# A change to a kernel

A Trainium2 kernel in Tile. Each change is traced through the code before it is run; then its result is given, and at the end why.

## The inputs

From the reference program:

~~~python
D_MODEL = 1024
BATCH = 1
SEQ = 512
DEPTH = 1
HEAD_DIM = 64
N_FOX_HEADS = 8
N_DIL_HEADS = 8
FOX_WIDTH = N_FOX_HEADS * HEAD_DIM
DIL_WIDTH = N_DIL_HEADS * HEAD_DIM
MIX_WIDTH = FOX_WIDTH + DIL_WIDTH
IN_WIDTH = 3 * FOX_WIDTH + N_FOX_HEADS + 3 * DIL_WIDTH
DILATION_PATTERNS = ((128, 1), (512, 4), (2048, 16))
Q_BLOCK = 128
RMS_EPS = 1e-6
NEG_INF = -1e30
PEER_HEADS = 8
PEER_NKEYS = 128
PEER_EXPERTS = PEER_NKEYS * PEER_NKEYS
PEER_TOPK = 16
PEER_QDIM = 256
PEER_HALF = PEER_QDIM // 2
PEER_CHUNK = 128
N_RET_HEADS = 8
RET_HEAD_DIM = D_MODEL // N_RET_HEADS
RET_WIDTH = N_RET_HEADS * RET_HEAD_DIM
RET_CHUNK = 128
ROPE_BASE = 10000.0
CONV_WIDTH = D_MODEL
CONV_GROUPS = 8
CONV_K = 3
FFN_HIDDEN = -(-8 * D_MODEL // (3 * 256)) * 256
EPS = 1e-6
N_MOD = 6
IN_SPLITS = [RET_WIDTH, RET_WIDTH, RET_WIDTH, RET_WIDTH,
             CONV_WIDTH, CONV_WIDTH, CONV_WIDTH,
             D_MODEL, D_MODEL]
IN_COLS = sum(IN_SPLITS)
_drawn_inputs = setup_inputs
def setup_inputs(seed=0):
    out = dict(first_inputs(seed))
    for name, value in second_inputs(seed + 1).items():
        if name != "x":
            out[name + "_2"] = value
    return out
def setup_inputs(seed=0):
    import zlib
    import numpy as np
    out = dict(_drawn_inputs(seed))
    spreads = {}
    factors = {'b_forget': 23.696,
     'ada_b_2': 3.128,
     'norm_mix_g_2': 8.0,
     'ret_w_out_2': 2.751,
     'norm_ffn_g_2': 64.0,
     'final_norm_g_2': 7.828}
    for name, (base, spread) in spreads.items():
        noise = np.random.default_rng([zlib.crc32(name.encode()), seed]).standard_normal(out[name].shape)
        drawn = base * np.exp(spread * noise) if base else spread * noise
        out[name] = __import__('jax').numpy.asarray(drawn.astype(out[name].dtype))
    for name, factor in factors.items():
        out[name] = (out[name] * factor).astype(out[name].dtype)
    return out
~~~

## The kernel

This version passes the check below. Parts that the changes do not touch are left out, as marked.

~~~python
from contextlib import ExitStack, contextmanager
import numpy as np
import concourse.bass as bass
import concourse.tile as tile
from concourse import mybir
from concourse._compat import with_exitstack
F32 = mybir.dt.float32
F32R = mybir.dt.float32r
BF16 = mybir.dt.bfloat16
I32 = mybir.dt.int32
U32 = mybir.dt.uint32
AF = mybir.ActivationFunctionType
OP = mybir.AluOpType
AX = mybir.AxisListType
T = 512
D = 1024
KD = 8
NTB = 4
NH = 8
HD = 64
HB = 22
NEXP = 16384
EPS = 1e-6
NEG = -1e30
LOW = -3.0e38
FP16 = mybir.dt.float16
ND = 3
GT = ND * 128
GSCALE = 2.0 ** 14
LEAD = 34
FAR = 20
NA = 5
LQ = (3,)
LU = (3,)
MT = 3
PACE = 1.0
ME = 8
MG = 1
GB = 8
VT = 3
NROW = 3
CAND = [(a, 16 // (a + 1)) for a in range(16)]
NCAND = sum(n for _, n in CAND)
def f32(ap):
    return ap.bitcast(F32)
def some(ap, s):
    return ap.rearrange("p (b t) -> p b t", t=128)[:, s]
ALL = slice(0, 4)
HALF = (slice(0, 2), slice(2, 4))
TAIL = (slice(0, 4, 3), slice(1, 3))
class Stats:
    def __init__(self, b):
        self.b = b
        self.ps = b.bank("at", "st")
        self.sum = b.tmp.tile([128, T], F32, tag="sum", bufs=1, name="sum")
        self.first = True
    def add(self, k, x, s=ALL):
        b, nc = self.b, self.b.nc
        sq = self.sum if k == 0 else b.tmp.tile([128, T], F32, tag="sq", bufs=2, name="sq")
        nc.scalar.activation(some(sq, s), some(x, s), AF.Square)
        if 0 < k < KD - 1:
            nc.vector.tensor_tensor(some(self.sum, s), some(self.sum, s), some(sq, s), OP.add)
        if k >= KD - 2:
            src = sq if k == KD - 1 else self.sum
            for tb in range(NTB)[s]:
                nc.tensor.matmul(self.ps[:, tb:tb + 1], lhsT=src[:, tb * 128:tb * 128 + 128], rhs=b.mean_w,
                                 start=self.first, stop=k == KD - 1, skip_group_check=True)
                self.first = False
    def mean(self, s=ALL):
        return self.ps[:, s]
class Builder:
    def __init__(self, ctx, tc, a, out):
        self.nc = tc.nc
        self.tc = tc
        self.a = a
        self.out = out
        ep = ctx.enter_context
        self.const = ep(tc.tile_pool(name="const", bufs=1))
        dram = ep(tc.tile_pool(name="dram", bufs=1, space=bass.MemoryType.DRAM))
        self.dr = {"negc": dram.tile([8, T], F32, name="negc_d"),
                   "gates": dram.tile([128, GT // 16, 128, 16], F32, name="gates_d"),
                   "gel": dram.tile([FAR, 128, GT], F32, name="gel_d")}
        self.big = ep(tc.tile_pool(name="big", bufs=1))
        self.w = ep(tc.tile_pool(name="w", bufs=3))
    @contextmanager
    def phase(self, name, slots, t2, banks, small=2):
        self.nt2, self.banks = t2, banks
        with ExitStack() as s:
            if slots:
                self.act = s.enter_context(self.tc.tile_pool(name="act" + name, bufs=slots, reuse_waits="tile"))
            self.tmp = s.enter_context(self.tc.tile_pool(name="tmp" + name, bufs=2, reuse_waits="tile"))
            self.small = s.enter_context(self.tc.tile_pool(name="small" + name, bufs=small, reuse_waits="tile"))
            self.psp = s.enter_context(self.tc.tile_pool(name="ps" + name, bufs=1, space=bass.MemoryType.PSUM, reuse_waits="tile"))
            yield
    def bank(self, tag, name, shape=(128, 512)):
        return self.psp.tile(list(shape), F32, tag=tag, bufs=self.banks[tag], name=name)
    def slot(self, shape, dt, name):
        return self.act.tile(shape, dt, tag="slot", name=name)
    def mm(self, name="mm"):
        return self.bank("mm", name)
    def t2(self, name, dt=F32, shape=(128, 512)):
        return self.tmp.tile(list(shape), dt, tag="t2", bufs=self.nt2, name=name)
    def wload(self, src, shape, low=None, to=None):
        nc = self.nc
        ws = self.w.tile(shape, F32, tag="ws", bufs=4, name="ws")
        nc.sync.dma_start(ws, src)
        wh, wl = to or (self.w.tile(shape, F32R, tag=n, bufs=3, name=n) for n in ("wh", "wl"))
        nc.scalar.activation(wh, ws, AF.Copy)
        (low or nc.vector).tensor_tensor(wl, ws, f32(wh), OP.subtract)
        return wh, wl
    def mm3(self, out, wh, wl, xh, xl, first, last):
        mm = self.nc.tensor.matmul
        mm(out, lhsT=wh, rhs=xh, start=first, stop=False)
        mm(out, lhsT=wh, rhs=xl, start=False, stop=False)
        mm(out, lhsT=wl, rhs=xh, start=False, stop=last)
    def proj_chunk(self, out, src, xh, xl, nk=KD, per=None, low=None):
        per = per or nk
        for k0 in range(0, nk, per):
            n = min(per, nk - k0)
            wh, wl = self.wload(src[:, k0:k0 + n, :], [128, n, 128], low)
            for k in range(n):
                self.mm3(out, wh[:, k], wl[:, k], xh[:, k0 + k], xl[:, k0 + k],
                         k0 + k == 0, k0 + k == nk - 1)
    def proj_nat(self, dst, src, xh, xl, copy, tags, tbs=range(NTB)):
        mm = self.nc.tensor.matmul
        acc = [self.bank(t, "nat") for t in tags]
        for b in range(4):
            wh, wl = self.wload(src[b], [128, 2, 512])
            for tb, o in zip(tbs, acc):
                t = slice(tb * 128, tb * 128 + 128)
                for j in range(2):
                    k = 2 * b + j
                    mm(o, lhsT=xh[:, k, t], rhs=wh[:, j], start=k == 0, stop=False)
                    mm(o, lhsT=xh[:, k, t], rhs=wl[:, j], start=False, stop=False)
                    mm(o, lhsT=xl[:, k, t], rhs=wh[:, j], start=False, stop=k == KD - 1)
            if b < 3:
                yield
        for tb, o in zip(tbs, acc):
            copy(tb, dst[:, tb], o)
        yield
    def split(self, hi, lo, src):
        self.nc.scalar.activation(hi, src, AF.Copy)
        self.nc.vector.tensor_tensor(lo, src, f32(hi), OP.subtract)
    def rsqrt(self, ms, name, eps=EPS):
        nc = self.nc
        v, w, y, t = (self.small.tile(list(ms.shape), F32, name=f"{name}{i}") for i in range(4))
        nc.vector.tensor_scalar(v, ms, float(eps), None, op0=OP.add)
        nc.vector.tensor_scalar(t.bitcast(I32), v.bitcast(I32), 1, None, op0=OP.logical_shift_right)
        nc.vector.tensor_scalar(y.bitcast(I32), t.bitcast(I32), -1.0, float(0x5F3759DF), op0=OP.mult, op1=OP.add)
        nc.vector.tensor_scalar(w, v, -0.5, None, op0=OP.mult)
        for _ in range(3):
            nc.vector.tensor_tensor(t, y, y, OP.mult)
            nc.vector.tensor_tensor(t, t, w, OP.mult)
            nc.vector.scalar_tensor_tensor(y, t, 1.5, y, op0=OP.add, op1=OP.mult)
        return y
    def spread(self, r, p=None):
        n = r.shape[1]
        if p is None:
            p = self.bank("at", "spread", (128, 4, 128))
        for i in range(n):
            self.nc.tensor.transpose(p[:, i], r[:, i:i + 1].to_broadcast([128, 128]), self.ident)
        return p[:, :n]
    def consts(self):
        nc, a, c = self.nc, self.a, self.const
        self.hT = self.big.tile([128, KD, T], F32, name="hT")
        self.xh = self.big.tile([128, KD, T], F32R, name="xh")
        self.xl = self.big.tile([128, KD, T], F32R, name="xl")
        self.xt = self.big.tile([128, D], F32, name="xt")
        self.mean_w = c.tile([128, 1], F32, name="mean_w")
        nc.vector.memset(self.mean_w, 1.0 / D)
        self.vec = c.tile([128, a["vecs"].shape[1]], F32, name="vec")
        nc.scalar.dma_start(self.vec, a["vecs"])
        self.ones1 = c.tile([128, 1], F32, name="ones1")
        nc.vector.memset(self.ones1, 1.0)
        o = self.a["vec_off"]
        self.v = {n: self.vec[:, o[n]:o[n] + w] for n, w in self.a["vec_w"].items()}
    def consts2(self):
        nc, a, c = self.nc, self.a, self.const
        self.ident = c.tile([128, 128], F32, name="ident")
        nc.sync.dma_start(self.ident, a["k_ident"])
        tri = c.tile([128, 128], F32, name="tri")
        nc.sync.dma_start(tri, a["k_tri"])
        self.bf = c.tile([8, 1], F32, name="bf")
        nc.sync.dma_start(self.bf, a["b_forget"])
        self.identb = c.tile([128, 128], BF16, name="identb")
        nc.vector.tensor_copy(self.identb, self.ident)
        self.tri = c.tile([128, 128], BF16, name="trib")
        nc.vector.tensor_copy(self.tri, tri)
    def ada(self, j):
        nc, a = self.nc, self.a
        if j == 0:
            self.cs = self.const.tile([128, KD], F32, name="cs")
            nc.scalar.activation(self.cs, self.v["c"], AF.Silu)
            self.mod = self.const.tile([128, 48], F32, name="mod")
        acc = self.tmp.tile([128, D], F32, tag="fa", bufs=2, name="ada")
        for k in range(KD):
            w = self.w.tile([128, D], F32, tag="ws", bufs=4, name="ws")
            nc.sync.dma_start(w, a["ada_w"][j, k])
            f = self.cs[:, k:k + 1]
            if k == 0:
                nc.scalar.activation(acc, w, AF.Copy, scale=f)
            elif k < NA:
                nc.vector.scalar_tensor_tensor(acc, w, f, acc, op0=OP.mult, op1=OP.add)
            else:
                nc.scalar.activation(w, w, AF.Copy, scale=f)
                nc.gpsimd.tensor_tensor(acc, acc, w, OP.add)
        p = self.bank("pt", "adaps")
        for m in range(8):
            nc.tensor.matmul(p[:, m:m + 1], lhsT=acc[:, m * 128:m * 128 + 128], rhs=self.ones1,
                             start=True, stop=True)
        nc.vector.tensor_tensor(self.mod[:, j * 8:j * 8 + 8], p[:, 0:8],
                                self.v["ada_b"][:, j * 8:j * 8 + 8], OP.add)
        if j == 5:
            self.gs = self.const.tile([128, 16], F32, name="gs")
            for i, (g, sc) in enumerate((("norm_mix_g", 1), ("norm_ffn_g", 4))):
                nc.vector.scalar_tensor_tensor(self.gs[:, i * 8:i * 8 + 8], self.mod[:, sc * 8:sc * 8 + 8], 1.0,
                                               self.v[g], op0=OP.add, op1=OP.mult)
    def norm_split(self, s, g, r, shift=None, each=None, p=None):
        nc = self.nc
        rs = self.spread(r, p)
        for k in range(KD):
            xh, xl = some(self.xh[:, k], s), some(self.xl[:, k], s)
            y = some(self.t2("y"), slice(0, r.shape[1]))
            nc.vector.scalar_tensor_tensor(y, some(self.hT[:, k], s), g[:, k:k + 1], rs, op0=OP.mult, op1=OP.mult)
            if shift is not None:
# ... lines 226 to 232 left out
            if shift is None or k % 2:
                (nc.gpsimd if k % 2 else nc.vector).tensor_tensor(xl, y, f32(xh), OP.subtract)
            if each:
                each(k, y)
    def proj_halves(self, outs, srcs, mid):
        w = [self.wload(i, [128, KD, 128], self.nc.gpsimd) for i in srcs]
        for h in range(2):
            if h:
                mid()
            t = slice(256 * h, 256 * h + 256)
            for o, (wh, wl) in zip(outs, w):
                for k in range(KD):
                    self.mm3(o[:, t], wh[:, k], wl[:, k], self.xh[:, k, t], self.xl[:, k, t], k == 0, k == KD - 1)
    def attention(self):
# ... lines 247 to 252 left out
        r = self.const.tile([128, NTB], F32, name="r1")
# ... lines 254 to 257 left out
        for b in range(4):
# ... lines 259 to 263 left out
            if b == 3:
                self.consts2()
                for k in range(KD):
                    st.add(k, self.hT[:, k])
                nc.vector.tensor_copy(r, self.rsqrt(st.mean(), "n1"))
            next(half[0])
        for _ in range(2):
            next(half[1])
        self.norm_split(ALL, g, r)
        for _ in half[1]:
            pass
        mh = self.slot([128, KD, T], F32R, "mixh")
        ml = self.slot([128, KD, T], F32R, "mixl")
        qk = self.qk(0)
        p = self.mm("fg")
        self.proj_chunk(p, a["w_in_t"][16], xh, xl)
        self.forget(p)
        for c in range(8):
            ahead = self.qk(c + 1) if c < 7 else None
            self.heads(c, *qk, v, mh, ml)
            qk = ahead
            if 1 <= c <= 6:
                self.ada(c - 1)
        self.half1 = self.const.tile([128, 2], F32, name="half1")
        def after(h, st):
            r = self.rsqrt(st.mean(HALF[h]), "n2")
            if h == 0:
                self.norm_split(HALF[0], self.v["norm2_g"], r)
            else:
                nc.vector.tensor_copy(self.half1, r)
        self.resid(a["w_out"], mh, ml, ("mm", "mm"), after)
    def qk(self, c):
        nc, a, xh, xl = self.nc, self.a, self.xh, self.xl
        kind = c // 4
        ks, qh, ql = ([self.tmp.tile([128, T], F32R, tag=f"{n}{i}", name=n) for i in range(2)]
                      for n in ("ks", "qh", "ql"))
        p = self.mm("q")
        self.proj_chunk(p, a["w_in_t"][8 * kind + c % 4], xh, xl)
        for i in range(2):
            u = p[64 * i:64 * i + 64]
            nc.gpsimd.memset(f32(ql[i][64:128]), 0.0)
            nc.scalar.activation(qh[i][0:64], u, AF.Copy, scale=HD ** -0.5)
            nc.scalar.activation(qh[i][64:128], u, AF.Copy, scale=HD ** -0.5)
            nc.vector.scalar_tensor_tensor(ql[i][0:64], u, HD ** -0.5, f32(qh[i][0:64]),
                                           op0=OP.mult, op1=OP.subtract)
        p = self.mm("k")
        self.proj_chunk(p, a["w_in_t"][8 * kind + 4 + c % 4], xh, xl)
        for i in range(2):
            u = p[64 * i:64 * i + 64]
            nc.scalar.activation(ks[i][0:64], u, AF.Copy)
            nc.vector.tensor_tensor(ks[i][64:128], u, f32(ks[i][0:64]), OP.subtract)
        return ks, qh, ql
    def heads(self, c, ks, qh, ql, v, mh, ml):
        nc, a = self.nc, self.a
        fox = c < 4
        den = self.small.tile([128, NTB, 2], F32, name="den")
        o = self.bank("o", "o", (128, NTB, 2, HD))
        bias = []
        for i in range(2):
            h = 2 * (c % 4) + i
            b = self.tmp.tile([128, T], F32, tag="bias", bufs=3, name="bias")
            if fox:
                nc.sync.dma_start(b, self.dr["negc"][h].partition_broadcast(128))
            else:
                nc.sync.dma_start(b, a["k_dil"][:, h])
            bias.append(b)
        for tb in range(NTB):
            n = 128 * (tb + 1)
            w = max(n, 256)
            t = slice(tb * 128, n)
            for i in range(2):
                s = self.bank("at", "s")
                nc.tensor.matmul(s[:, :w], lhsT=qh[i][:, t], rhs=ks[i][:, :w], start=True, stop=False)
                nc.tensor.matmul(s[:, :w], lhsT=ql[i][:, t], rhs=ks[i][:, :w], start=False, stop=not fox)
                if fox:
                    nc.tensor.matmul(s[:, t], lhsT=self.identb, rhs=self.tri, start=False, stop=True)
                b = bias[i][:, :n] if fox else bias[i][:, 512 - n:]
                e = self.tmp.tile([128, T], F32, tag="e", bufs=4, name="e")
                m = self.small.tile([128, 1], F32, tag="m", bufs=4, name="m")
                nc.vector.tensor_tensor_reduce(e[:, :n], s[:, :n], b, scale=-1.0, scalar=3.0e38,
                                               op0=OP.add, op1=OP.min, accum_out=m)
                nc.scalar.activation(e[:, :n], e[:, :n], AF.Exp, bias=m, scale=-1.0, accum_out=den[:, tb, i:i + 1])
                pt = self.bank("pt", "pt", (128, 4, 128))
                for sb in range(tb + 1):
                    nc.tensor.transpose(pt[:, sb], e[:, sb * 128:sb * 128 + 128], self.ident)
                pts = self.tmp.tile([128, 4, 128], F32, tag="pts", bufs=3, name="pts")
                if i:
                    nc.vector.tensor_copy(pts[:, :tb + 1], pt[:, :tb + 1])
                else:
                    nc.scalar.activation(pts[:, :tb + 1], pt[:, :tb + 1], AF.Copy)
                for sb in range(tb + 1):
                    nc.tensor.matmul(o[:, tb, i], lhsT=pts[:, sb],
                                     rhs=v[:, sb, (2 * c + i) * HD:(2 * c + i + 1) * HD],
                                     start=sb == 0, stop=sb == tb)
        rd = self.small.tile([128, NTB, 2], F32, name="rd")
        nc.vector.reciprocal(rd, den)
        mix = self.tmp.tile([128, NTB, 2, HD], F32, tag="mix", bufs=1, name="mix")
        nc.vector.tensor_tensor(mix, o, rd[:, :, :, None].to_broadcast([128, NTB, 2, HD]), OP.mult)
        p = self.bank("pt", "mt")
        for tb in range(NTB):
            nc.tensor.transpose(p[:, tb * 128:tb * 128 + 128], mix[:, tb].rearrange("p i d -> p (i d)"), self.ident)
        self.split(mh[:, c], ml[:, c], p)
    def resid(self, w, xh, xl, tags, after, gate=None):
        nc = self.nc
        st = Stats(self)
        def add(m, p, t, s):
            h = self.hT[:, m, t]
            if gate is None:
                nc.vector.tensor_tensor(h, p[:, t], h, OP.add)
            else:
                nc.vector.scalar_tensor_tensor(h, p[:, t], gate[:, m:m + 1], h, op0=OP.mult, op1=OP.add)
            st.add(m, self.hT[:, m], s)
        n = KD - len(tags)
        for m in range(n):
            p = self.mm("res")
            self.proj_chunk(p, w[m], xh, xl)
            add(m, p, slice(0, T), ALL)
        keep = self.slot([128, KD - n, 2, KD, 128], F32R, "wlast")
        ws = [self.wload(w[m], [128, KD, 128], to=(keep[:, m - n, 0], keep[:, m - n, 1])) for m in range(n, KD)]
        ps = [self.bank(t, "res") for t in tags]
        for h in range(2):
            t = slice(256 * h, 256 * h + 256)
            for m in range(n, KD):
                p, (wh, wl) = ps[m - n], ws[m - n]
                for k in range(KD):
                    self.mm3(p[:, t], wh[:, k], wl[:, k], xh[:, k, t], xl[:, k, t], k == 0, k == KD - 1)
                add(m, p, t, HALF[h])
            after(h, st)
    def forget(self, p):
        nc = self.nc
        f1, f2 = (self.tmp.tile([8, 2, T], F32, tag="fa", bufs=2, name="fg") for _ in range(2))
        z, m, e, u = f1[:, 0], f1[:, 1], f2[:, 0], f2[:, 1]
        nc.vector.tensor_scalar(z, p[0:8], self.bf, None, op0=OP.add)
        nc.vector.scalar_tensor_tensor(m, z, -1.0, z, op0=OP.mult, op1=OP.min)
        nc.scalar.activation(e, m, AF.Exp)
        nc.vector.tensor_scalar(u, e, 1.0, None, op0=OP.add)
        nc.vector.tensor_scalar(m, u, 1.0, None, op0=OP.subtract)
        nc.vector.tensor_tensor(e, e, m, OP.subtract)
        nc.vector.reciprocal(m, u)
        nc.vector.tensor_tensor(e, e, m, OP.mult)
        nc.scalar.activation(m, u, AF.Ln)
        nc.vector.tensor_tensor(e, e, m, OP.add)
        nc.vector.scalar_tensor_tensor(e, z, 0.0, e, op0=OP.min, op1=OP.subtract)
        nc.vector.memset(z, 1.0)
        nc.vector.tensor_tensor_scan(u, z, e, 0.0, op0=OP.mult, op1=OP.add)
        nc.vector.tensor_scalar(z, u, -1.0, None, op0=OP.mult)
        nc.scalar.dma_start(self.dr["negc"], z)
    def queries(self):
        nc, a = self.nc, self.a
        xh, xl = self.xh, self.xl
        xp = {}
        def xt(k, y):
            if k % 4 == 0:
                xp[0] = self.bank("at", "xt")
            nc.tensor.transpose(xp[0][:, k % 4 * 128:k % 4 * 128 + 128], y[:, 1], self.ident)
            if k % 4 == 3:
                nc.scalar.activation(self.xt[:, k // 4 * 512:k // 4 * 512 + 512], xp[0], AF.Copy)
        self.ef = self.big2.tile([128, NTB, 8, 16], F32, name="ef")
        self.g = self.big2.tile([128, NTB, 8, 16], F32, name="g")
        pend = None
        for c in range(16):
            if c % 4 == 0:
                tv = self.small.tile([128, 4, NTB, 16], F32, name="tv")
                ti = self.small.tile([128, 4, NTB, 16], U32, name="ti")
            if c == 0:
                ps = [self.mm("q") for _ in range(3)]
                self.proj_halves(ps, [a["wq"][i] for i in range(3)],
                                 lambda: self.norm_split(HALF[1], self.v["norm2_g"], self.half1, each=xt))
            if c < 3:
                p = ps[c]
            else:
                p = self.mm("q")
                self.proj_chunk(p, a["wq"][c], xh, xl, low=nc.vector if c % 4 in LQ else nc.gpsimd)
            q = self.t2("qc")
            nc.scalar.activation(q, p, AF.Copy)
            sk = self.tmp.tile([128, 128], F32, tag="sk", bufs=3, name="sk")
            nc.sync.dma_start(sk, a["subkeys"][c])
            s = self.bank("at", "sp", (128, 4, 128))
            for tb in range(NTB):
                nc.tensor.matmul(s[:, tb], lhsT=q[:, tb * 128:tb * 128 + 128], rhs=sk,
                                 start=True, stop=True)
            sc = self.tmp.tile([128, 4, 128], F32, tag="sc", bufs=3, name="sc")
            nc.scalar.activation(sc, s, AF.Copy)
            for tb in range(NTB):
                self.top16(sc[:, tb], tv[:, c % 4, tb], ti[:, c % 4, tb])
            self.more(nc.vector if c % 4 in LU else nc.gpsimd)
            if pend is not None:
                next(pend, None)
            if c % 4 == 3:
                pend = self.level2(c // 4, tv, ti)
        for _ in pend:
            for _ in range(MT):
                self.more(nc.gpsimd)
    def level2(self, grp, tv, ti):
        nc = self.nc
        tf = self.small.tile([128, 4, NTB, 16], F32, name="tf")
        nc.scalar.activation(tf, ti, AF.Copy)
        v = tv.rearrange("p (h q) t k -> p h q t k", q=2)
        x = tf.rearrange("p (h q) t k -> p h q t k", q=2)
        x1 = self.small.tile([128, 2, NTB, 16], F32, name="x1")
        nc.scalar.activation(x1, x[:, :, 0], AF.Copy, scale=128.0)
        cand = self.small.tile([128, 2, NTB, NCAND], F32, name="cand")
        cidx = self.small.tile([128, 2, NTB, NCAND], F32, name="cidx")
        o = 0
        for i, n in CAND:
            sh = [128, 2, NTB, n]
            nc.vector.tensor_tensor(cand[:, :, :, o:o + n], v[:, :, 1, :, 0:n],
                                    v[:, :, 0, :, i:i + 1].to_broadcast(sh), OP.add)
            nc.gpsimd.tensor_tensor(cidx[:, :, :, o:o + n], x[:, :, 1, :, 0:n],
                                    x1[:, :, :, i:i + 1].to_broadcast(sh), OP.add)
            o += n
        yield
        cv = self.small.tile([128, 2, NTB, 16], F32, name="cv")
        ci = self.small.tile([128, 2, NTB, 16], U32, name="ci")
        cf = self.small.tile([128, 2, NTB, 16], FP16, name="cf")
        for h in range(2):
            for tb in range(NTB):
                self.top16(cand[:, h, tb], cv[:, h, tb], ci[:, h, tb])
            nc.scalar.activation(cf[:, h], ci[:, h], AF.Copy)
        e = self.small.tile([128, 2, NTB, 16], F32, name="ex")
        nc.vector.tensor_tensor(e, cv, cv[:, :, :, 0:1].to_broadcast([128, 2, NTB, 16]), OP.subtract)
        nc.scalar.activation(e, e, AF.Exp)
        yield
        for h in range(2):
            for tb in range(NTB):
                oh = self.tmp.tile([128, NCAND, 16], FP16, tag="oh", bufs=3, name="oh")
                nc.vector.tensor_tensor(oh, self.iotac, cf[:, h, tb, None, :].to_broadcast([128, NCAND, 16]),
                                        OP.is_equal)
                ov = self.tmp.tile([128, NCAND, 16], F32, tag="ov", bufs=2, name="ov")
                (nc.vector if grp == 3 and tb % 2 else nc.gpsimd).tensor_tensor(ov, oh, cidx[:, h, tb, :, None].to_broadcast([128, NCAND, 16]), OP.mult)
                nc.vector.tensor_reduce(self.ef[:, tb, 2 * grp + h], ov.rearrange("p c k -> p k c"),
                                        axis=AX.X, op=OP.add)
            if h == 0:
                yield
        z = self.small.tile([128, 2, NTB], F32, name="z")
        nc.vector.tensor_reduce(z, e, axis=AX.X, op=OP.add)
        nc.vector.reciprocal(z, z)
        nc.vector.tensor_tensor(self.g[:, :, 2 * grp:2 * grp + 2].rearrange("p t h k -> p h t k"), e,
                                z[:, :, :, None].to_broadcast([128, 2, NTB, 16]), OP.mult)
    def top16(self, s, v, i):
        nc = self.nc
        n = s.shape[-1]
        nc.vector.max(v[:, 0:8], s)
        nc.vector.max_index(i[:, 0:8], v[:, 0:8], s)
        r = self.small.tile([128, 128], F32, tag="rest", bufs=2, name="rest")
        nc.vector.match_replace(r[:, :n], v[:, 0:8], s, LOW)
        nc.vector.max(v[:, 8:16], r[:, :n])
        nc.vector.max_index(i[:, 8:16], v[:, 8:16], r[:, :n])
    def gates(self):
        nc = self.nc
        eu = self.small.tile([128, NTB, 128], U32, bufs=1, name="eu")
        nc.vector.tensor_copy(eu, self.ef.rearrange("p t h k -> p t (h k)"))
        self.eidx = self.big2.tile([128, 128], U32, name="eidx")
        nc.vector.tensor_copy(self.eidx, eu[:, NTB - 1])
        self.gt = self.big2.tile([128, 128], F32, name="gt")
        nc.vector.tensor_copy(self.gt, self.g[:, NTB - 1].rearrange("p h k -> p (h k)"))
        iu = self.small.tile([128, 2, ND, 128], U32, bufs=1, name="iu")
        nc.vector.tensor_scalar(iu[:, 0], eu[:, :ND], 7, None, op0=OP.logical_shift_right)
        nc.vector.tensor_scalar(iu[:, 1], eu[:, :ND], 127, None, op0=OP.bitwise_and)
        iff = self.small.tile([128, 2, ND, 128], F32, bufs=1, name="iff")
        nc.vector.tensor_copy(iff, iu)
        iT = [self.small.tile([128, GT], FP16, bufs=1, name=f"iT{j}") for j in range(2)]
        gT = [self.small.tile([128, GT], FP16, bufs=1, name=f"gT{j}") for j in range(2)]
        for j in range(3):
            p = self.bank("at", "it")
            for tb in range(ND):
                src = iff[:, j, tb] if j < 2 else self.g[:, tb].rearrange("p h k -> p (h k)")
                nc.tensor.transpose(p[:, tb * 128:tb * 128 + 128], src, self.ident)
            if j < 2:
                nc.scalar.activation(iT[j], p[:, :GT], AF.Copy)
            else:
                nc.scalar.activation(gT[0], p[:, :GT], AF.Copy, scale=GSCALE)
                nc.vector.scalar_tensor_tensor(gT[1], p[:, :GT], GSCALE, gT[0], op0=OP.mult, op1=OP.subtract)
        for c in range(GT // 16):
            gs = self.tmp.tile([128, 128, 16], F32, tag="gs", bufs=2, name="gst")
            for q in range(2):
                t0 = 16 * c + 8 * q
                o = [self.tmp.tile([128, 128, 8], FP16, tag=f"o{j}", name=f"o{j}") for j in range(4)]
                def bc(x):
                    return x[:, None, t0:t0 + 8].to_broadcast([128, 128, 8])
                nc.vector.tensor_tensor(o[0], self.iota8, bc(iT[0]), OP.is_equal)
                nc.vector.tensor_tensor(o[1], self.iota8, bc(iT[1]), OP.is_equal)
                nc.vector.tensor_tensor(o[2], o[1], bc(gT[0]), OP.mult)
                nc.gpsimd.tensor_tensor(o[3], o[1], bc(gT[1]), OP.mult)
                for w in range(2):
                    p = self.bank("g", "gp", (128, 4, 128))
                    for t in range(4):
                        i = 4 * w + t
                        nc.tensor.matmul(p[:, t], lhsT=o[0][:, :, i], rhs=o[2][:, :, i], start=True, stop=False)
                        nc.tensor.matmul(p[:, t], lhsT=o[0][:, :, i], rhs=o[3][:, :, i], start=False, stop=True)
                    nc.scalar.activation(gs[:, :, 8 * q + 4 * w:8 * q + 4 * w + 4],
                                         p.rearrange("p t i -> p i t"), AF.Copy, scale=1.0 / GSCALE)
            nc.sync.dma_start(self.gd[:, c], gs)
            if c % MG == 0:
                self.more()
    def more(self, low=None):
        i = self.un
        if i - FAR >= min(128, self.vn + LEAD):
            return
        self.un += 1
        j = i - FAR if i >= FAR else 128 - FAR + i
        h = self.gel.tile([128, GT], F32, tag="gel", bufs=LEAD, name="gel")
        if i < 128:
            self.upart(j, h, low)
        if i < FAR:
            self.nc.sync.dma_start(self.dr["gel"][i], h)
            return
        if i >= 128:
            self.nc.sync.dma_start(h, self.dr["gel"][i - 128])
        self.hid[j] = h
    def upart(self, j, h, low):
        nc = self.nc
        wh, wl = self.wload(self.a["u_blk"][j], [128, KD, 128], low)
        p = self.pu.tile([128, GT], F32, tag="u", bufs=2, name="up")
        for k in range(KD):
            self.mm3(p, wh[:, k], wl[:, k], self.xh[:, k, :GT], self.xl[:, k, :GT], k == 0, k == KD - 1)
        nc.scalar.activation(h, p, AF.Gelu)
    def vprep(self, j, low):
        nc = self.nc
        if j % GB == 0:
            self.gr = self.tmp.tile([128, GT // 16, GB, 16], F32, tag="gr", bufs=2, name="gr")
            nc.sync.dma_start(self.gr, self.gd[:, :, j:j + GB, :])
        w = self.hid.pop(j)
        wv = w.rearrange("p (c t) -> p c t", t=16)
        nc.vector.tensor_tensor(wv, wv, self.gr[:, :, j % GB], OP.mult)
        ah = self.tmp.tile([128, GT], F32R, tag="ah", bufs=VT, name="ah")
        al = self.tmp.tile([128, GT], F32R, tag="al", bufs=VT, name="al")
        self.split(ah, al, w)
        vh, vl = self.wload(self.a["v_blk"][j], [128, D], low)
        return j, ah, al, vh, vl
    def vmul(self, tb, q, j, ah, al, vh, vl):
        mm = self.nc.tensor.matmul
        t = slice(tb * 128, tb * 128 + 128)
        d = slice(q * 512, q * 512 + 512)
        o = self.oacc[2 * tb + q]
        mm(o, lhsT=ah[:, t], rhs=vh[:, d], start=j == 0, stop=False)
        mm(o, lhsT=ah[:, t], rhs=vl[:, d], start=False, stop=False)
        mm(o, lhsT=al[:, t], rhs=vh[:, d], start=False, stop=j == 127)
    def row(self, table, j):
        u = self.tmp.tile([128, D], F32, tag="row", bufs=NROW, name="row")
        self.nc.gpsimd.indirect_dma_start(out=u, out_offset=None, in_=self.a[table],
                                          in_offset=bass.IndirectOffsetOnAxis(ap=self.eidx[:, j:j + 1], axis=0))
        return u
    def gather_step(self, i):
        nc = self.nc
        if i == 0:
            self.hg = self.small.tile([128, 128], F32, bufs=1, name="hg")
            self.wg = self.small.tile([128, 128], F32, bufs=1, name="wg")
            self.acc = self.tmp.tile([128, D], F32, tag="acc", bufs=1, name="acc")
        if i < 128:
            u = self.row("peer_u", i)
            scr = self.tmp.tile([128, D], BF16, tag="scr", bufs=1, name="scr")
            nc.vector.tensor_tensor_reduce(scr, u, self.xt, scale=1.0, scalar=0.0,
                                           op0=OP.mult, op1=OP.add, accum_out=self.hg[:, i:i + 1])
            return
        j = i - 128
        if j == 0:
            nc.scalar.activation(self.wg, self.hg, AF.Gelu)
            nc.vector.tensor_tensor(self.wg, self.wg, self.gt, OP.mult)
        u = self.row("peer_v", j)
        if j == 0:
            nc.vector.tensor_scalar(self.acc, u, self.wg[:, 0:1], None, op0=OP.mult)
        else:
            nc.vector.scalar_tensor_tensor(self.acc, u, self.wg[:, j:j + 1], self.acc, op0=OP.mult, op1=OP.add)
    def back(self, tb, q, src):
        nc = self.nc
        p = self.pu.tile([128, 4, 128], F32, tag="u", bufs=2, name="bk")
        for j in range(4):
            nc.tensor.transpose(p[:, j], src[:, j * 128:j * 128 + 128], self.ident)
        h = self.hT[:, 4 * q:4 * q + 4, tb * 128:tb * 128 + 128]
        nc.vector.tensor_tensor(h, p, h, OP.add)
        sq = self.tmp.tile([128, 4, 128], F32, tag="row", bufs=NROW, name="sqt")
        nc.scalar.activation(sq, h, AF.Square)
        for j in range(4):
            k = 4 * q + j
            nc.tensor.matmul(self.st4[:, tb], lhsT=sq[:, j], rhs=self.gw[:, k], start=k == 0, stop=k == 7)
    def between(self, s, p):
        nc = self.nc
        v = self.small.tile([128, 2, 2], F32, name="v4")
        nc.vector.tensor_scalar(v[:, 0], self.st4[:, s, 0], EPS, None, op0=OP.add)
        nc.vector.scalar_tensor_tensor(v[:, 1], v[:, 0], EPS, self.st4[:, s, 1], op0=OP.mult, op1=OP.add)
        r = self.rsqrt(v, "n3", 0.0)
        nc.vector.tensor_copy(self.r1[:, s], r[:, 0])
        if p is None:
            nc.vector.tensor_copy(self.half1, r[:, 1])
        else:
            self.norm_split(s, self.gg, r[:, 1], self.mod[:, 0:8], p=p)
    def peer(self):
        nc, tc = self.nc, self.tc
        self.hid = {}
        self.un = self.vn = 0
        with ExitStack() as s:
            self.gd = self.dr["gates"]
            self.big2 = s.enter_context(tc.tile_pool(name="big2", bufs=1, reuse_waits="tile"))
            self.gel = s.enter_context(tc.tile_pool(name="gel", bufs=1, reuse_waits="tile"))
            self.pu = s.enter_context(tc.tile_pool(name="pu", bufs=1, space=bass.MemoryType.PSUM, reuse_waits="tile"))
            with self.phase("q", 0, 4, {"mm": 3, "at": 3}):
                self.iotac = self.small.tile([128, NCAND, 16], FP16, bufs=1, name="iotac")
                nc.gpsimd.iota(self.iotac, pattern=[[1, NCAND], [0, 16]], base=0, channel_multiplier=0,
                               allow_small_or_imprecise_dtypes=True)
                self.queries()
            with self.phase("g", 0, 1, {"at": 2, "g": 4}):
                self.iota8 = self.small.tile([128, 128, 8], FP16, bufs=1, name="iota8")
                nc.gpsimd.iota(self.iota8, pattern=[[1, 128], [0, 8]], base=0, channel_multiplier=0,
                               allow_small_or_imprecise_dtypes=True)
                self.gates()
            with self.phase("e", 0, 2, {"acc": 6}):
                self.oacc = [self.bank("acc", f"oacc{i}") for i in range(6)]
                last = []
                for _ in range(ME):
                    self.more(nc.gpsimd)
                done, spent, total = 0, 0, 256 - self.un
                with tc.manual_schedule(engines={mybir.EngineType.Pool}):
                    for j in range(128):
                        ahead = min(128, self.un)
                        self.more(nc.gpsimd)
                        ahead = min(128, self.un) - ahead
                        x = self.vprep(j, None if ahead else nc.gpsimd)
                        if j < 128 - VT:
                            for i in range(6):
                                self.vmul(i // 2, i % 2, *x)
                        else:
                            last.append(x)
                        self.vn = j + 1
                        spent += 1 + ahead
                        while done < (256 if j == 127 else min(256, 256 * PACE * spent / total)):
                            self.gather_step(done)
                            done += 1
                self.gw = self.small.tile([128, KD, 2], F32, bufs=1, name="gw")
# ... lines 693 to 696 left out
                self.gg = self.const.tile([128, KD], F32, name="gg")
                nc.vector.tensor_tensor(self.gg, gf, self.gs[:, 0:8], OP.mult)
                self.r1 = self.const.tile([128, NTB], F32, name="rn")
                for tb in range(ND):
                    for q in range(2):
                        for x in last:
                            self.vmul(tb, q, *x)
                        o = self.tmp.tile([128, 512], F32, tag="row", bufs=NROW, name="oev")
# ... lines 705 to 729 left out
        for dst, turn, add in ((self.sin, 0.0, 0.0), (self.cos, 0.25, np.pi / 2)):
# ... lines 731 to 789 left out
        def after(h, st):
            r = self.rsqrt(st.mean(HALF[h]), "n4")
            if h == 0:
                self.norm_split(HALF[0], self.gs[:, 8:16], r, self.mod[:, 24:32])
            else:
                nc.vector.tensor_copy(self.half1, r)
# ... lines 796 to 821 left out
        def add(m, p, t, s):
            h = self.hT[:, m, t]
            nc.vector.scalar_tensor_tensor(h, p[:, t], self.mod[:, 40 + m:41 + m], h, op0=OP.mult, op1=OP.add)
            st.add(m, self.hT[:, m], s)
# ... lines 826 to 851 left out
    def ret_head(self, h, xh, xl, v, zh, zl):
        nc, a = self.nc, self.a
        qk = []
        for sec in range(2):
# ... lines 856 to 860 left out
            q = self.tmp.tile([128, T], F32, tag="rq", bufs=3, name="rq")
# ... lines 862 to 865 left out
        dec = self.tmp.tile([128, T], F32, tag="dec", name="dec")
        nc.sync.dma_start(dec, a["k_decay"][h])
        sc = self.tmp.tile([128, 1280], F32, tag="rsc", bufs=1, name="rsc")
# ... lines 869 to 880 left out
        st = self.small.tile([128, 4, 6], F32, name="st")
        mv = self.small.tile([128, 4, 2], F32, name="mv")
# ... lines 883 to 899 left out
    def conv_chunk(self, m, xh, xl, ch, cl):
# ... lines 901 to 907 left out
        u = self.tmp.tile([128, T + 2], F32, tag="u", name="uu")
# ... lines 909 to 921 left out
def body(ctx, tc, a, out):
    b = Builder(ctx, tc, a, out)
    b.consts()
    with b.phase("a", 3, 2, {"at": 2, "mm": 2, "o": 2, "pt": 2}):
        b.attention()
    b.peer()
    with b.phase("s", 5, 3, {"at": 2, "pt": 1, "o": 1, "mm": 4}):
        b.mixer()
    with b.phase("f", 6, 5, {"at": 2, "mm": 4}):
        b.ffn()
def cols(w):
    k, n = w.shape
    return np.ascontiguousarray(w.reshape(k // 128, 128, n // 128, 128).transpose(2, 1, 0, 3))
def rows(w):
    n = w.shape[1]
    return np.ascontiguousarray(w.reshape(4, 2, 128, n // 512, 512).transpose(3, 0, 2, 1, 4))
def part(v):
    return np.ascontiguousarray(v.reshape(-1, 128).T)
def layout(x):
# ... lines 941 to 944 left out
    t = [w[:, 0:1024], w[:, 1544:2568], w[:, 1536:1664]]
    f["w_in_t"] = cols(np.concatenate(t, axis=1))
    f["w_in_v"] = rows(np.concatenate([w[:, 1024:1536], w[:, 2568:3080]], axis=1))
    f["b_forget"] = np.ascontiguousarray(i["b_forget"].reshape(8, 1))
    f["w_out"] = cols(i["w_out"][0])
# ... lines 950 to 967 left out
    vec = {"norm1_g": part(i["norm1_g"]), "norm2_g": part(i["norm2_g"]), "normf_g": part(i["normf_g"]),
# ... lines 969 to 971 left out
           "inv_freq": np.concatenate([inv, inv]).astype(np.float32).reshape(128, 1)}
    f["vecs"] = np.ascontiguousarray(np.concatenate(list(vec.values()), axis=1))
    p = np.arange(128)
    f["k_ident"] = np.eye(128, dtype=np.float32)
    f["k_tri"] = np.where(p[None, :] <= p[:, None], 0.0, NEG).astype(np.float32)
    d = p[:, None] - np.arange(T)[None, :] + 384
    mult = ((d >= 0) & (d <= 128)).astype(np.int64) + ((d >= 0) & (d % 4 == 0)) + ((d >= 0) & (d % 16 == 0))
# ... lines 979 to 992 left out
def kernel(**inputs):
# ... lines 994 to 999 left out
    for n, v in arrays.items():
        feed[f"in_{n}"] = v
        a[n] = nc.dram_tensor(f"in_{n}", v.shape, mybir.dt.from_np(v.dtype), kind="ExternalInput").ap()
    out = nc.dram_tensor("out_0", (128, KD, T), F32, kind="ExternalOutput").ap()
# ... lines 1004 to 1009 left out
~~~

## The check

Each version is built for the chip and then run in the instruction-level simulator with its race detector on. The run must end, and the outputs must be finite and agree with the reference within bounds. A version can fail by a data race, a semaphore race, a deadlock, NaN or inf, wrong values, a read of memory that it has not written, or a refusal by the build. The simulator fills memory that was never written with NaN and refuses most reads of bytes that still belong to an earlier tile. Tile gives a tile its slot at its first write; tiles of one tag take their slots in the order in which the code first writes them, while other ready work may be reordered; a deadlock over slots is found when the kernel is built.

## Change 1, to the kernel above

~~~diff
--- before.py
+++ after.py
@@ -32,7 +32,7 @@
 NA = 5
 LQ = (3,)
 LU = (3,)
-MT = 3
+MT = 2
 PACE = 1.0
 ME = 8
 MG = 1
@@ -451,6 +451,14 @@
                 next(pend, None)
             if c % 4 == 3:
                 pend = self.level2(c // 4, tv, ti)
+        next(pend)
+        nc.scalar.activation(self.g, self.g, AF.Exp)
+        z = self.small.tile([128, NTB, 8], F32, name="z")
+        nc.vector.tensor_reduce(z, self.g, axis=AX.X, op=OP.add)
+        nc.vector.reciprocal(z, z)
+        nc.vector.tensor_tensor(self.g, self.g, z[:, :, :, None].to_broadcast([128, NTB, 8, 16]), OP.mult)
+        for _ in range(MT):
+            self.more(nc.gpsimd)
         for _ in pend:
             for _ in range(MT):
                 self.more(nc.gpsimd)
@@ -480,9 +488,8 @@
             for tb in range(NTB):
                 self.top16(cand[:, h, tb], cv[:, h, tb], ci[:, h, tb])
             nc.scalar.activation(cf[:, h], ci[:, h], AF.Copy)
-        e = self.small.tile([128, 2, NTB, 16], F32, name="ex")
+        e = self.g[:, :, 2 * grp:2 * grp + 2].rearrange("p t h k -> p h t k")
         nc.vector.tensor_tensor(e, cv, cv[:, :, :, 0:1].to_broadcast([128, 2, NTB, 16]), OP.subtract)
-        nc.scalar.activation(e, e, AF.Exp)
         yield
         for h in range(2):
             for tb in range(NTB):
@@ -495,11 +502,6 @@
                                         axis=AX.X, op=OP.add)
             if h == 0:
                 yield
-        z = self.small.tile([128, 2, NTB], F32, name="z")
-        nc.vector.tensor_reduce(z, e, axis=AX.X, op=OP.add)
-        nc.vector.reciprocal(z, z)
-        nc.vector.tensor_tensor(self.g[:, :, 2 * grp:2 * grp + 2].rearrange("p t h k -> p h t k"), e,
-                                z[:, :, :, None].to_broadcast([128, 2, NTB, 16]), OP.mult)
     def top16(self, s, v, i):
         nc = self.nc
         n = s.shape[-1]
~~~

### Trace

1. The diff, hunk by hunk:
- `MT = 3` becomes `MT = 2`. This alters how often `self.more(nc.gpsimd)` is called at the end of `queries`, and so the `gel` tiles, the `u` banks of `pu`, and the counter `self.un`.
- In `queries`, after the loop over c: a bare `next(pend)`, an in-place Exp over all of `self.g` [128, 4, 8, 16], a tile `z` [128, 4, 8] in `small`, a reduce, a reciprocal, an in-place multiply of `self.g`, and `MT` calls of `more`. The drain loop over `pend` stays behind them.
- In `level2`, `e` is no longer a `small` tile named `ex`. It is a view of `self.g[:, :, 2 * grp:2 * grp + 2]`, and the per-group Exp is gone.
- At the end of `level2`, the per-group `z`, reduce, reciprocal and the multiply into `self.g` are removed.

2. Shapes. `self.g[:, :, 2g:2g+2].rearrange("p t h k -> p h t k")` is [128, 2, 4, 16], equal to `cv`. The reduce of [128, 4, 8, 16] over X gives [128, 4, 8], equal to `z`. `z[:, :, :, None].to_broadcast([128, NTB, 8, 16])` has three free dims on both sides, all fp32 in SBUF. The Exp is on ScalarE and the arithmetic on VectorE, and both reach SBUF. The operands are legal as written.

3. Space. `ex` and the old `z` leave `small` (512 bytes and 32 bytes per buffer); the new `z` takes 128 bytes per buffer. The pool shrinks, so no sum is needed.

4. Does the lower `MT` break the count of `gel` tiles? The c loop makes 16 calls. The drain now makes 2 after the bare `next`, plus 2 at each remaining yield. Step 6 counts the yields: two remain after the bare one, so 4 more, 22 in all against 16 + 9 = 25 before. `gates` adds 24 calls (GT // 16 = 24, MG = 1), giving 46, and `ME` adds 8, giving 54. The guard `i - FAR >= min(128, self.vn + LEAD)` stops at i = 54 with vn = 0. The earlier version reached 49 after `gates` and was capped at 54. Both enter the expert loop with `self.un` = 54, `hid` holding j = 0..33 in 34 buffers. The guard closes this count.

5. Who writes `self.g`, and when? In `level2` the only write is now `nc.vector.tensor_tensor(e, cv, cv[:, :, :, 0:1]...)`, which stands after the first `yield` and before the second. `queries` creates the tile and writes nothing into it before the generators run. Each group fills 2 of the 8 head columns.

6. The stages of `level2`, by its yields:
- Stage 1: `tf`, `x1`, `cand`, `cidx`; ends at the `yield` after `o += n`.
- Stage 2: `top16` into `cv` and `ci`, `cf`, then `e`; ends at the `yield` behind the subtraction.
- Stage 3: h = 0 of the one-hot part; ends at `if h == 0: yield`.
- Stage 4: h = 1, then the generator ends.

7. First trips, group 0. At c = 3, `pend` is still None, so the call is skipped, and `pend = self.level2(0, tv, ti)` is made without running. c = 4 runs stage 1, c = 5 runs stage 2 and writes g columns 0:2, c = 6 runs stage 3, c = 7 runs stage 4 before `pend` becomes group 1.

8. Middle and late trips. Group 1 runs at c = 8..11 and writes columns 2:4 at c = 9. Group 2 runs at c = 12..15 and writes columns 4:6 at c = 13. At c = 15, `next(pend, None)` finishes group 2, then `pend = self.level2(3, tv, ti)` is created. Nothing of group 3 has run when the loop over c ends.

9. The new tail. Does one `next(pend)` bring group 3 as far as its write of columns 6:8? It enters the body and stops at the first `yield`, the one after the `CAND` loop. Only `cand` and `cidx` of group 3 exist at that point. `cv` has not even been allocated, and columns 6:8 of `self.g` have no writer.

10. The next statement is `nc.scalar.activation(self.g, self.g, AF.Exp)`. It reads all 512 elements per partition, 128 of them (columns 6:8 for four token blocks) never written under this tile. Could reordering bring the group 3 write in front? That write is traced later, in the drain loop, and it touches bytes the Exp accesses, so dependency tracking makes it follow the Exp and the multiply. No schedule supplies these values.

11. What do those bytes hold? `self.g` lives in `big2`, opened after phase "a" closed its pools. The bytes either carry what an earlier phase's tile left or are untouched NaN fill. Either way the Exp reads memory that its own tile never wrote, which the check refuses. The exact address is not needed.

12. What follows if execution went on? The drain loop then runs stage 2 of group 3, which writes raw `cv - cv[0]` into columns 6:8: no Exp and no division would be applied. Those gates would be zero for the top candidate and negative for the rest, and `gates` would take them as they are. That is a second fault, wrong values, and it stands behind the read of step 10 in time.

13. Groups 0 to 2. Their differences are written before the Exp, and the Exp, reduce, reciprocal and multiply run over per-head rows of 16, so the softmax is the same arithmetic as before. The hand-over from VectorE to ScalarE and back is through `self.g`, a tile whose accesses are tracked. No race appears here.

14. `z` and deadlock: `z` has one allocation in the phase, and `e` no longer asks for a slot. The removed blocks take no wait that another tile needs, as the remaining consumers of `cidx`, `cf` and `self.ef` are unchanged.

15. Weighing. Certain on every schedule and first in time is the Exp reading columns 6:8 of `self.g` before group 3's stage 2 writes them. NaN on the way would be the same fault seen one step later, and the missing softmax for group 3 is met later still. The forecast is a refused read of memory not written.

Verdict before the run: it reads memory that it has not written, or goes out of bounds (chance of passing: 2 in 100).

### Result

The version read memory that it had not written, or went out of bounds.

~~~text
RuntimeError: Attempt to read data for sbuf tensor g_2954 (id: 508) accessed memory that's potentially conflicting with
  - mixh_467 (line 98, id: 66)
~~~

## Trying a fix

Steps 9 to 11 found it. The refused tensor `g_2954` is `self.g`, and `mixh_467` is the attention tile `mixh`, whose bytes still show under columns 6:8. The Exp needs group 3's second stage before it, so a second `next(pend)` must precede it.

~~~diff
--- before.py
+++ after.py
@@ -452,4 +452,7 @@
             if c % 4 == 3:
                 pend = self.level2(c // 4, tv, ti)
+        next(pend)
+        for _ in range(MT):
+            self.more(nc.gpsimd)
         next(pend)
         nc.scalar.activation(self.g, self.g, AF.Exp)
~~~

Group 3 now writes columns 6:8 before the whole-tile Exp, so every element is written and every head normalised once; this also cures step 12. The drain keeps stages 3 and 4, which leave `self.g` alone. Calls of `more` in `queries` are 16 + 2 + 2 + 2 = 22, and 54 is reached before the expert loop as before. No new tile or slot is asked for, so little risk remains. Chance of passing: 93 in 100.

The patched version passed the check.

The pass confirms that one more `next(pend)` is enough on every element read. The patch cures the fault, keeps the merged Exp and division whole, and adds only the order that the data needs. It gives up the Exp's place ahead of group 3's second stage. The count of 22 follows from the code, not from the run. The patched version was not run on a chip. No other printed place needs mending.

## Why change 1 failed

The deciding rule, that the simulator refuses most reads of bytes which still belong to an earlier tile, this Exp's among them, comes from the check and the message; how far each `next` runs a generator comes from the code. Before the change, each group's Exp read only the tile `e` that its own stage had just filled, and `self.g` was read only by `gates`, after the drain.

A chip would be harmed too (not run). The late write would overwrite the normalised junk with raw differences, and group 3 would keep gates without Exp or division.

The trace in hindsight. No step needed left-out lines. Steps 9 and 10 decided the case; step 10 holds, and so does step 9's answer. Step 9's words that only `cand` and `cidx` of group 3 exist there are false: stage 1 has also made `tf` and `x1`, as step 6 lists. Neither touches `self.g`, so the verdict stands. The recount agrees: 128 unwritten elements per partition, 16 + 2 + 4 = 22 calls of `more` against 25, then 46 and 54, with 34 entries in `hid`. Step 11 left open whether the bytes were NaN fill or an earlier tile's; the message settles that. Step 12's second fault, raw differences for group 3, is real in the failing code and absent from the patched version, where the Exp and the division come after the write.

To carry over. When work done per group inside a generator is merged into one pass over the whole tile, count the yields the last group has passed at that point, and check that its write lies before the last one reached.
